# A change to a kernel

A Trainium2 kernel in raw Bass. Each change is traced through the code before it is run; then its result is given, and at the end why.

## The inputs

From the reference program:

~~~python
D_MODEL = 1024
BATCH = 1
SEQ = 512
DEPTH = 1
DEC_BATCH = 8
DEC_SEQ = 8
PAST_LEN = 4096
PAGE_SIZE = 128
H_R = 4
DK_R = 128
DV_R = 256
QK_R = H_R * DK_R
V_R = H_R * DV_R
H_M = 4
DH_M = 256
W_M = H_M * DH_M
CONV_W = 4
N_KEYS = 128
N_EXPERTS = N_KEYS * N_KEYS
P_HEADS = 8
P_DKEY = 256
P_HALF = P_DKEY // 2
P_TOPK = 16
P_BLOCK = 256
CHUNK = 128
ROPE_BASE = 10000.0
EPS = 1e-6
IN_SIZES = (QK_R, QK_R, V_R, V_R, W_M, W_M, W_M, H_M, H_M, D_MODEL, D_MODEL)
IN_WIDTH = 2 * QK_R + 2 * V_R + 3 * W_M + 2 * H_M + 2 * D_MODEL
kernel_name = 'hybrid_retention_mlstm_peer_step'
_drawn_inputs = setup_inputs
def setup_inputs(seed: int = 0) -> dict:
    key = jax.random.key(seed)
    ks = jax.random.split(key, 32)
    f32 = jnp.float32
    def nrm(k, shape, scale):
        return jax.random.normal(k, shape, f32) * scale
    def gain(k, shape):
        return 1.0 + 0.01 * jax.random.normal(k, shape, f32)
    return {
        'x_prompt': nrm(ks[0], (BATCH, SEQ, D_MODEL), 1.0),
        'x_sample': nrm(ks[1], (DEC_BATCH, DEC_SEQ, D_MODEL), 1.0),
        'state_ret': nrm(ks[2], (DEPTH, DEC_BATCH, H_R, DK_R, DV_R), 2.0),
        'state_mlstm_C': nrm(ks[3], (DEPTH, DEC_BATCH, H_M, DH_M, DH_M), 0.5),
        'state_mlstm_n': nrm(ks[4], (DEPTH, DEC_BATCH, H_M, DH_M), 0.5),
        'state_mlstm_m': nrm(ks[5], (DEPTH, DEC_BATCH, H_M), 1.0),
        'state_conv': nrm(ks[6], (DEPTH, DEC_BATCH, CONV_W - 1, W_M), 1.0),
        'norm1_g': gain(ks[7], (DEPTH, D_MODEL)),
        'w_in': nrm(ks[8], (DEPTH, D_MODEL, IN_WIDTH), D_MODEL ** -0.5),
        'b_i': nrm(ks[9], (DEPTH, H_M), 0.1),
        'b_f': 3.0 + nrm(ks[10], (DEPTH, H_M), 0.5),
        'conv_w': nrm(ks[11], (DEPTH, CONV_W, W_M), 0.5),
        'conv_b': nrm(ks[12], (DEPTH, W_M), 0.02),
        'w_mq': nrm(ks[13], (DEPTH, H_M, DH_M, DH_M), DH_M ** -0.5),
        'w_mk': nrm(ks[14], (DEPTH, H_M, DH_M, DH_M), DH_M ** -0.5),
        'ret_norm_g': gain(ks[15], (DEPTH, H_R, DV_R)),
        'mlstm_norm_g': gain(ks[16], (DEPTH, H_M, DH_M)),
        'w_br': nrm(ks[17], (DEPTH, V_R, D_MODEL), V_R ** -0.5),
        'w_bm': nrm(ks[18], (DEPTH, W_M, D_MODEL), W_M ** -0.5),
        'w_out': nrm(ks[19], (DEPTH, D_MODEL, D_MODEL), D_MODEL ** -0.5),
        'norm2_g': gain(ks[20], (DEPTH, D_MODEL)),
        'w_pq': nrm(ks[21], (DEPTH, D_MODEL, P_HEADS * P_DKEY), D_MODEL ** -0.5),
        'sub_keys1': nrm(ks[22], (DEPTH, N_KEYS, P_HALF), P_HALF ** -0.5),
        'sub_keys2': nrm(ks[23], (DEPTH, N_KEYS, P_HALF), P_HALF ** -0.5),
        'expert_u': nrm(ks[24], (DEPTH, N_EXPERTS, D_MODEL), D_MODEL ** -0.5),
        'expert_v': nrm(ks[25], (DEPTH, N_EXPERTS, D_MODEL), P_HEADS ** -0.5),
        'norm_f_g': gain(ks[26], (D_MODEL,)),
    }
def setup_inputs(seed=0):
    import zlib
    import numpy as np
    out = dict(_drawn_inputs(seed))
    spreads = {}
    factors = {'ret_norm_g': 25.065, 'mlstm_norm_g': 28.388, 'norm2_g': 12.685, 'norm_f_g': 31.276}
    for name, (base, spread) in spreads.items():
        noise = np.random.default_rng([zlib.crc32(name.encode()), seed]).standard_normal(out[name].shape)
        drawn = base * np.exp(spread * noise) if base else spread * noise
        out[name] = __import__('jax').numpy.asarray(drawn.astype(out[name].dtype))
    for name, factor in factors.items():
        out[name] = (out[name] * factor).astype(out[name].dtype)
    return out
~~~

## The kernel

This version passes the check below. Parts that the changes do not touch are left out, as marked.

~~~python
import math
import numpy as np
import concourse.bass as bass
from concourse import mybir
from contextlib import ExitStack
F32 = mybir.dt.float32
F32R = mybir.dt.float32r
U32 = mybir.dt.uint32
ACT = mybir.ActivationFunctionType
ALU = mybir.AluOpType
AX = mybir.AxisListType.X
P = 128
D = 1024
KD = D // P
SEQ = 512
NB = 8
TS = 8
NS = NB * TS
NCH = SEQ // P
NT = NCH + 1
TOK = SEQ + NS
HALF_TOK = TOK // 2
PAST = 4096
H = 4
DK = 128
DV = 256
DH = 256
CW = 4
QK_R = H * DK
V_R = H * DV
PH = 8
NKEY = 128
TOPK = 16
# ... lines 34 to 38 left out
GRP = 512
C_QKVG = 0
C_XM = 2 * QK_R + 2 * V_R
C_VM = C_XM + D
C_IF = C_XM + 3 * D
# ... lines 44 to 50 left out
def _tables():
    t = {}
    lg = _log_gamma()
    half = DK // 2
# ... lines 55 to 63 left out
    scale = np.float32(DK ** -0.5)
# ... lines 65 to 94 left out
    where, at, parts = {}, 0, []
# ... lines 96 to 107 left out
        self.upper, self.upper_words = None, 0
    def set_upper(self, tensor, words):
        self.upper, self.upper_words = tensor, words
    def take(self, *shape, at=None):
        n = int(np.prod(shape))
        if at is None and self.top < self.words < self.top + n:
            self.top = self.words
        a = self.top if at is None else at
        if at is None:
            self.top += n
        if a < self.words:
            assert a + n <= self.words, (a, n, self.words)
            v = self.tensor[:, a:a + n]
        else:
            a -= self.words
            assert a + n <= self.upper_words, (a, n, self.upper_words)
            v = self.upper[:, a:a + n]
        if len(shape) == 1:
            return v
        names = "abcd"[:len(shape)]
        return v.rearrange("p (" + " ".join(names) + ") -> p " + " ".join(names),
                           **{k: s for k, s in zip(names[1:], shape[1:])})
class Chain:
    def __init__(self, eng, sem):
        self.eng, self.sem, self.n = eng, sem, 0
# ... lines 133 to 136 left out
def rows(c):
    return P if c < NCH else NS
# ... lines 139 to 142 left out
class SplitProducts:
    UK = 2
    U = KD // UK
    def __init__(self, sem, prefix, xs, ws, wf, nf, products):
        self.xs, self.ws, self.wf, self.nf, self.products = xs, ws, wf, nf, products
        self.arrived = [sem(f"{prefix}_w_arrived{i}") for i in range(nf)]
        self.hi, self.lo, self.steps = sem(prefix + "_split_hi"), sem(prefix + "_split_lo"), sem(prefix + "_steps")
# ... lines 150 to 155 left out
    def product_done(self, g, j):
        return self.start(g) + self.U - 1 + j + 1
    def load(self, sp, g, u, first, weight):
        if not first or u >= self.nf:
            sp.wait_ge(self.lo, self.U * g + (u + 1 - self.nf))
        sp.dma_start(self.wf[:, u % self.nf], weight[:, u * self.UK:(u + 1) * self.UK, :]).then_inc(self.arrived[u % self.nf], 16)
    def split_hi(self, act, g, u, first, x=None):
        act.wait_ge(self.arrived[u % self.nf], 16 * ((self.U // self.nf) * g + (u // self.nf + 1)))
        if u >= 2:
            act.wait_ge(self.steps, self.unit_done(g, u - 2))
        elif not first:
            act.wait_ge(self.steps, self.unit_done(g - 1, self.U - 2 + u))
        k = slice(u * self.UK, (u + 1) * self.UK)
        if x is not None:
            act.activation(self.xs[:, 0, k, :], x[:, k, :], ACT.Copy)
        act.activation(self.ws[:, u % 2, 0], self.wf[:, u % self.nf], ACT.Copy).then_inc(self.hi, 1)
    def split_lo(self, dve, g, u, x=None):
        dve.wait_ge(self.hi, self.U * g + (u + 1))
        k = slice(u * self.UK, (u + 1) * self.UK)
        if x is not None:
            dve.tensor_tensor(self.xs[:, 1, k, :], x[:, k, :], self.xs[:, 0, k, :].bitcast(F32), ALU.subtract)
        dve.tensor_tensor(self.ws[:, u % 2, 1], self.wf[:, u % self.nf], self.ws[:, u % 2, 0].bitcast(F32),
                          ALU.subtract).then_inc(self.lo, 1)
    def multiply(self, pe, g, bank, token_major, free):
        passes = ((0, 0), (0, 1), (1, 0))
        for u in range(self.U):
            pe.wait_ge(self.lo, self.U * g + (u + 1))
            for j in range(NT if token_major else GRP // P):
                if u == 0:
                    free(j)
                for kk in range(self.UK):
                    k = u * self.UK + kk
                    for xp, wp in passes:
                        flags = dict(start=k == 0 and xp + wp == 0, stop=k == KD - 1 and xp == 1)
                        w = self.ws[:, u % 2, wp, kk]
                        if token_major:
                            ins = pe.matmul(bank[j][0:rows(j), :], self.xs[:, xp, k, j * P:j * P + rows(j)], w, **flags)
                        else:
                            for half in range(2):
                                ins = pe.matmul(bank[2 * j + half][:, 0:HALF_TOK], w[:, j * P:(j + 1) * P],
                                                self.xs[:, xp, k, half * HALF_TOK:(half + 1) * HALF_TOK], **flags)
                if u == self.U - 1:
                    ins.then_inc(self.steps, 1)
            if u < self.U - 1:
                ins.then_inc(self.steps, 1)
def program(nc, I, O, upto=9):
    with ExitStack() as ctx:
        LOWER = NTAB + len(COLS) * KD + 4 * KD * TOK + NT * H * (DH + 1) + NT * D + NT * 2 * H
        UPPER = 53200 - LOWER
        SPLIT = 2 * KD * TOK + 2 * 2 * SplitProducts.UK * GRP
        A = Arena(ctx.enter_context(nc.sbuf_tensor("lower", [P, LOWER], F32)), LOWER)
        bank = [ctx.enter_context(nc.psum_tensor(f"bank{i}", [P, GRP], F32)) for i in range(8)]
        tab = A.take(NTAB)
        T = {k: tab[:, a:a + n] for k, (a, n) in _WHERE.items()}
        cols = A.take(len(COLS), KD)
        col = {k: cols[:, i, :] for i, k in enumerate(COLS)}
        xnT = A.take(KD, TOK)
        yrT = A.take(KD, TOK)
        BASE = A.top
        held = []
        def sem(name):
            held.append(nc.alloc_semaphore(name=name))
            return held[-1]
        def give_back():
# ... lines 220 to 227 left out
        env = dict(nc=nc, I=I, O=O, A=A, bank=bank, T=T, tab=tab, cols=cols, col=col, xnT=xnT, yrT=yrT, sem=sem)
        def plain_upper(stack, name):
            A.set_upper(stack.enter_context(nc.sbuf_tensor(name, [P, UPPER], F32)), UPPER)
        def split_upper(stack, name):
            A.set_upper(stack.enter_context(nc.sbuf_tensor(name, [P, UPPER - SPLIT], F32)), UPPER - SPLIT)
            xs = stack.enter_context(nc.sbuf_tensor(name + "_x_split", [P, 2 * KD * TOK], F32R))
            ws = stack.enter_context(nc.sbuf_tensor(name + "_w_split", [P, 2 * 2 * SplitProducts.UK * GRP], F32R))
            env["xs"] = xs[:, :].rearrange("p (s k t) -> p s k t", s=2, k=KD)
            env["ws"] = ws[:, :].rearrange("p (r s k c) -> p r s k c", r=2, s=2, k=SplitProducts.UK)
        proj = A.take(NT, 2 * QK_R + 2 * V_R)
        PROJ_END = A.top
        with ExitStack() as upper:
            split_upper(upper, "upper1")
            norm_and_retention_projection(env, proj)
        A.top = PROJ_END
        with ExitStack() as upper:
            plain_upper(upper, "upper2")
            retention(env, proj)
        if upto <= 2:
            return
        A.top = BASE
        v = A.take(NT, H, DH + 1)
        o = A.take(NT, D)
        kT = A.take(KD, TOK)
        qT = A.take(KD, TOK)
# ... lines 253 to 259 stand in the diff
        A.top = LOWER
        with ExitStack() as upper:
            plain_upper(upper, "upper4")
            mlstm(env, v, o, kT, qT, gates)
        hmT = qT
        if upto <= 4:
            return
        give_back()
        A.top = BASE
        x1 = A.take(NT, D)
        xn2 = A.take(NT, D)
        with ExitStack() as upper:
            split_upper(upper, "upper5")
            A.top = LOWER
            xn2T = merge_and_norm(env, hmT, kT, x1, xn2)
            if upto <= 5:
                return
            A.top = BASE + 2 * NT * D
            scores = A.take(NGRP, 2 * NKEY, at=BASE - 2 * KD * TOK)
            query_scores(env, xn2, xn2T, scores)
        A.top = BASE + 2 * NT * D
        with ExitStack() as upper:
            plain_upper(upper, "upper7")
            experts(env, x1, xn2, scores)
def transpose_tile(pe, src, ident, banks, n, last_sem, before=None):
    for half in range(2):
        if before:
            before(half)
        for j in range(4):
            k = half * 4 + j
            ins = pe.transpose(banks[half][:, j * P:j * P + n], src[0:n, k * P:(k + 1) * P], ident[0:n, 0:n])
        ins.then_inc(last_sem, 1)
def quarter(b, n):
    return b[:, :].rearrange("p (k t) -> p k t", k=4)[:, :, 0:n]
def norm_and_retention_projection(env, proj):
    nc, I, A, T, bank, sem = (env[k] for k in ("nc", "I", "A", "T", "bank", "sem"))
    xnT, col = env["xnT"], env["col"]
    NF = 4
    wf = A.take(NF, SplitProducts.UK, GRP)
    ms = A.take(NT, 1)
    x, junk = proj[:, :, 0:D], proj[:, 0, D:2 * D]
    NG = proj.shape[2] // GRP
    split = SplitProducts(sem, "p1", env["xs"], env["ws"], wf, NF, NT)
    U = split.U
    tables, loaded = sem("p1_tables"), sem("p1_x_loaded")
    squares, roots, normed = sem("p1_squares"), sem("p1_roots"), sem("p1_normed")
    turned, kept = sem("p1_turned"), sem("p1_kept")
    copied, own = sem("p1_copied"), sem("p1_own")
    w_in = I["w_in"].rearrange("(k p) c -> p k c", p=P)
    with nc.Block() as block:
        @block.sync
        def _(sp):
            sp.dma_start(x[:, 0:NCH, :], I["x_prompt"].rearrange("(t p) d -> p t d", p=P)).then_inc(loaded, 16)
            sp.dma_start(x[0:NS, NCH, :], I["x_sample"]).then_inc(loaded, 16)
            sp.dma_start(env["tab"], I["tables"]).then_inc(tables, 16)
            sp.dma_start(env["cols"].rearrange("p a b -> p (a b)"), I["cols"]).then_inc(tables, 16)
# ... lines 316 to 321 left out
        def _(act):
# ... lines 323 to 329 left out
            for c in range(NT):
                n = rows(c)
                act.activation(ms[0:n, c, :], ms[0:n, c, :], ACT.Sqrt, bias=EPS, scale=1.0 / D).then_inc(roots, 1)
            def copy_out(g):
                for c in range(NT):
                    n = rows(c)
                    act.wait_ge(split.steps, split.product_done(g, c))
                    act.activation(proj[0:n, c, bass.ds(g * GRP, GRP)], bank[c][0:n, :], ACT.Copy).then_inc(copied, 1)
            act.wait_ge(kept, 2 * NT)
# ... lines 339 to 347 left out
        def _(dve):
# ... lines 349 to 355 left out
            for c in range(NT):
                n = rows(c)
                for half in range(2):
                    dve.wait_ge(turned, 2 * c + half + 1)
                    k = 4 * half
                    dve.tensor_tensor(xnT[:, k:k + 4, c * P:c * P + n], quarter(bank[6 + half], n),
                                      bc(col["norm1_g"][:, k:k + 4], P, 4, n), ALU.mult).then_inc(kept, 1)
            dve.wait_ge(kept, 2 * NT)
# ... lines 364 to 369 left out
        def _(pe):
            pe.wait_ge(tables, 32)
            for c in range(NT):
                pe.wait_ge(normed, c + 1)
                def free(half, c=c):
                    if c:
                        pe.wait_ge(kept, 2 * (c - 1) + half + 1)
                transpose_tile(pe, x[:, c, :], T["ident"], bank[6:8], rows(c), turned, free)
            split.multiply(pe, 0, bank, True, lambda c: None)
            with pe.Fori(1, NG) as g:
                split.multiply(pe, g, bank, True, lambda c: pe.wait_ge(copied, NT * (g - 1) + (c + 1)))
def retention(env, proj):
    nc, I, O, A, T, bank, sem = (env[k] for k in ("nc", "I", "O", "A", "T", "bank", "sem"))
# ... lines 383 to 385 left out
    qT, kT, qdT = A.take(H, P), A.take(H, P), A.take(H, P)
# ... lines 387 to 401 left out
    masked, stored = sem("p2_masked"), sem("p2_stored")
    UNITS = 2 * H
    with nc.Block() as block:
        @block.sync
        def _(sp):
            for h in range(H):
                sp.dma_start(SS[:, h], I["state_ret"].rearrange("b h k v -> h k b v")[h]).then_inc(states, 16)
            sp.wait_ge(new_state, NCH * H)
            sp.dma_start(O["ret_p"].rearrange("h k v -> k h v"), S).then_inc(stored, 16)
            for h in range(H):
                sp.wait_ge(new_state, NCH * H + NB * (h + 1))
                sp.dma_start(O["ret_s"].rearrange("b h k v -> h k b v")[h], SS[:, h]).then_inc(stored, 16)
            sp.wait_ge(stored, 16 * (H + 1))
        @block.scalar
        def _(act):
            for c in range(NT):
                n = rows(c)
                g = proj[0:n, c, 2 * QK_R + V_R:]
                act.activation(g, g, ACT.Silu).then_inc(silu, 1)
            for c in range(NT):
# ... lines 422 to 426 left out
                act.activation(qT[:, :, 0:n], quarter(bank[0], n), ACT.Copy).then_inc(q_out, 1)
                act.wait_ge(turned, 2 * c + 2)
                act.activation(kT[:, :, 0:n], quarter(bank[1], n), ACT.Copy).then_inc(k_out, 1)
                act.wait_ge(var, c + 1)
                act.activation(rstd[0:n, :], mv[0:n, :, 1], ACT.Sqrt, bias=EPS).then_inc(root, 1)
        @block.vector
        def _(dve):
            chain = Chain(dve, own)
            for c in range(NT):
                n = rows(c)
                sample = c == NCH
# ... lines 438 to 469 left out
                if not sample:
                    dve.wait_ge(kv, c + 1)
                    dve.wait_ge(ydone, c + 1)
                    for h in range(H):
                        src = bank[5 + h // 2][:, (h % 2) * DV:(h % 2 + 1) * DV]
                        if c == 0:
                            dve.tensor_copy(S[:, h], src).then_inc(new_state, 1)
# ... lines 477 to 479 left out
                else:
                    dve.wait_ge(ydone, c + 1)
                    for u in range(UNITS):
                        dve.wait_ge(kv, NCH + u + 1)
                        for j in range(4):
                            h, b = u // 2, (u % 2) * 4 + j
                            src = bank[5 + j // 2][:, (j % 2) * DV:(j % 2 + 1) * DV]
# ... lines 487 to 511 left out
        def _(pe):
            for c in range(NT):
                n = rows(c)
                sample = c == NCH
# ... lines 516 to 549 left out
                if not sample:
# ... lines 551 to 560 left out
                                            proj[0:n, c, 2 * QK_R + h * DV:2 * QK_R + (h + 1) * DV], start=True, stop=True)
                        ins.then_inc(kv, 1)
                pe.wait_ge(yn, c + 1)
                for half in range(2):
                    if c or half:
                        pe.wait_ge(ykept, 2 * c + half)
                    for j in range(4):
                        k = half * 4 + j
                        ins = pe.transpose(bank[7][:, j * P:j * P + n], y[0:n].rearrange("p h v -> p (h v)")[:, k * P:(k + 1) * P],
                                           T["ident"][0:n, 0:n])
                    ins.then_inc(yturned, 1)
def token_tiles_of(half):
    if half == 0:
        return [(0, HALF_TOK, False)]
    return [(HALF_TOK, SEQ - HALF_TOK, False), (SEQ, NS, True)]
def mlstm_projection(env, v, o, kT, qT, gates):
# ... lines 577 to 624 stand in the diff
            sp.wait_ge(stored, 32)
# ... lines 626 to 656 stand in the diff
            dve.memset(gates.rearrange("p c g -> p (c g)"), 0.0)
            dve.memset(v[:, :, :, DH], 1.0)
            dve.memset(xm[:, :, 0:PAD], 0.0).then_inc(cleared, 1)
            dve.wait_ge(past_turned, 1)
            dve.tensor_copy(xs[:, :, :, 0:PAD],
# ... lines 662 to 669 stand in the diff
                    w = col[f"conv_w{i}"][:, j:j + 1]
                    for out, src in ((out_p, xm[:, j, i:i + SEQ]), (out_s, xs[:, j, :, i:i + TS])):
                        if i == 0:
                            ins = dve.tensor_scalar(out, src, w, col["conv_b"][:, j:j + 1], ALU.mult, ALU.add)
                        else:
                            ins = dve.scalar_tensor_tensor(out=out, in0=src, scalar=w, in1=out, op0=ALU.mult, op1=ALU.add)
                    if j == KD - 1 and i == CW - 1:
# ... lines 677 to 685 stand in the diff
            dve.tensor_tensor(gates[0:NS, NCH, :], bank[7][0:NS, NCH * 2 * H:NT * 2 * H], bias[0:NS], ALU.add).then_inc(if_kept, 1)
# ... lines 687 to 696 stand in the diff
            n = NB * PAD
# ... lines 698 to 749 stand in the diff
    NE = DH + 1
    lf, a, b = A.take(NT, H), A.take(NT, H), A.take(NT, H)
    sp_ = A.take(NT, H)
    m_prev = A.take(2, H)
    m_last = A.take(2, H)
    top_, mb, u, w_prev, floor_ = A.take(H), A.take(2 * H), A.take(H), A.take(H), A.take(H)
    expo, wkd = A.take(2 * H), A.take(2 * H)
    den = A.take(H)
    stats, mv, rstd = A.take(H, 6), A.take(H, 2), A.take(H)
    dA, dM, dW = A.take(H, P), A.take(H, P), A.take(H, P)
    tmp, prob = A.take(H, P), A.take(H, P)
    qh, kw, yb = A.take(H, 2, P), A.take(H, DH), A.take(H, NE)
    Cp = A.take(H, 2, NE)
    Cs = A.take(2, NB, 2 * NE).rearrange("p s b (e n) -> p s b e n", e=2)
    qz = A.take(2, NB, NS)
    n_rows = A.take(DH)
    nT_in, nT_out = A.take(2, NB * H), A.take(2, H + NB * H)
    decm, decB = A.take(NB, H), A.take(NB, H)
    kz = A.take(NB, DH, at=0)
    names = ("small loads0 loads1 stored stored_h0 stored_h1 absolute lf_in lf_done b_done a_done own act_own diagA bcA mx diagM "
             "w_en diagW picked bcM bcW scores kturned expo wkd masked dwT probs qh kw y ycopied kv C_new var root ydone "
             "yturned hm qz kz decm dec_done dec_in n_turned n_in n_out n_out_turned n_out_rows n_col ml").split()
    S = {x: sem("p4_" + x) for x in names}
    C_dram = I["state_C"].rearrange("b h (e p) v -> h p b e v", p=P)
    C_out = O["C_s"].rearrange("b h (e p) v -> h p b e v", p=P)
    qTv = qT.rearrange("p (h e) t -> p h e t", h=H)
    with nc.Block() as block:
        @block.sync
        def _(sp):
            def load(h):
                for e in range(2):
                    sp.dma_start(Cs[:, h % 2, :, e, 0:DH], C_dram[h][:, :, e, :]).then_inc(S[f"loads{h % 2}"], 16)
            sp.dma_start(n_rows[0:NB * H, :], I["state_n"]).then_inc(S["small"], 16)
            for s in range(NB):
                sp.dma_start(m_prev[s * TS:(s + 1) * TS, 1, :], I["state_m"][s:s + 1, :].broadcast_to([TS, H])).then_inc(S["small"], 16)
# ... lines 785 to 787 left out
            for e in range(2):
                sp.dma_start(O["C_p"].rearrange("h (e p) v -> e p h v", p=P)[e], Cp[:, :, e, 0:DH]).then_inc(S["stored"], 16)
            for h in range(H):
                sp.wait_ge(S["n_col"], h + 1)
                for e in range(2):
                    sp.dma_start(C_out[h][:, :, e, :], Cs[:, h % 2, :, e, 0:DH]).then_inc(S[f"stored_h{h % 2}"], 16)
# ... lines 794 to 797 left out
            sp.dma_start(O["n_p"], n_rows[0:H, :]).then_inc(S["stored"], 16)
            sp.dma_start(O["n_s"], n_rows[H:H + NB * H, :]).then_inc(S["stored"], 16)
            sp.dma_start(O["m_p"], m_last[0:1, 0, :]).then_inc(S["stored"], 16)
            sp.dma_start(O["m_s"], m_last[0:NS:TS, 1, :]).then_inc(S["stored"], 16)
            sp.wait_ge(S["stored"], 16 * 6)
# ... lines 803 to 805 left out
        def _(act):
# ... lines 807 to 810 left out
            act.activation(sp_, sp_, ACT.Ln, bias=1.0).then_inc(S["absolute"], 1)
            for c in range(NT):
# ... lines 813 to 815 left out
                act.activation(floor_[0:n], mb[0:n, H:2 * H], ACT.Exp, scale=-1.0).then_inc(S["w_en"], 1)
# ... lines 817 to 819 left out
                for h in range(H):
                    act.activation(tmp[0:n, h, 0:n], tmp[0:n, h, 0:n], ACT.Exp, bias=a[0:n, c, h:h + 1]).then_inc(S["dwT"], 1)
                if c:
                    act.wait_ge(S["ydone"], c)
                for h in range(H):
                    act.wait_ge(S["y"], H * c + h + 1)
                    act.activation(yb[0:n, h], bank[6 + h % 2][0:n, 0:NE], ACT.Copy).then_inc(S["ycopied"], 1)
                act.wait_ge(S["var"], c + 1)
                act.activation(rstd[0:n, :], mv[0:n, :, 1], ACT.Sqrt, bias=EPS).then_inc(S["root"], 1)
        @block.vector
        def _(dve):
# ... lines 831 to 835 left out
            dve.wait_ge(S["small"], 16 * (NB + 1))
# ... lines 837 to 845 left out
            for c in range(NT):
                n = rows(c)
                sample = c == NCH
# ... lines 849 to 890 left out
                for half in range(2):
                    dve.wait_ge(S["kturned"], 2 * c + half + 1)
                    dve.tensor_tensor(kw[0:n, 2 * half:2 * half + 2], bank[4 + half][0:n, :].rearrange("p (h e) -> p h e", h=2),
                                      bc(wkd[0:n, 2 * half:2 * half + 2], n, 2, DH), ALU.mult).then_inc(S["kw"], 1)
# ... lines 895 to 907 left out
                else:
# ... lines 909 to 917 left out
                    for h in range(H):
# ... lines 919 to 935 left out
                        dve.tensor_copy(n_out_v[:, :, :, h], Cs[:, h % 2, :, :, DH].rearrange("p b e -> p e b")).then_inc(S["n_col"], 1)
                    dve.wait_ge(S["n_out_turned"], 1)
                    dve.tensor_copy(n_rows[0:H + NB * H, :], bank[3][0:H + NB * H, 0:DH]).then_inc(S["n_out_rows"], 1)
# ... lines 939 to 957 left out
                dve.tensor_tensor(oc, yb[0:n, :, 0:DH], oc, ALU.mult).then_inc(S["ydone"], 1)
# ... lines 959 to 964 left out
        def _(pe):
            pe.wait_ge(S["small"], 16 * (NB + 1))
# ... lines 967 to 977 left out
            for c in range(NT):
                n = rows(c)
                sample = c == NCH
# ... lines 981 to 1057 left out
def merge_and_norm(env, hmT, kT, x1, xn2):
    nc, I, A, T, bank, sem = (env[k] for k in ("nc", "I", "A", "T", "bank", "sem"))
    xnT, yrT = env["xnT"], env["yrT"]
    XG = D // GRP
    NF = 4
    NB4 = GRP // P
    wf = A.take(NF, SplitProducts.UK, GRP)
# ... lines 1065 to 1070 left out
    w_in = I["w_in"].rearrange("(k p) c -> p k c", p=P)
# ... lines 1072 to 1075 left out
    GATES, BRANCHES = XG * 2, XG * 4
    NG = XG * len(kinds)
    split = SplitProducts(sem, "p5", env["xs"], env["ws"], wf, NF, [NB4] * BRANCHES + [NT] * XG)
    U = split.U
# ... lines 1080 to 1083 left out
    def weight(g):
        return kinds[g // XG][0][:, :, (g % XG) * GRP:(g % XG + 1) * GRP]
    def operand(g):
        return kinds[g // XG][1] if g in (0, GATES, GATES + XG, BRANCHES) else None
    with nc.Block() as block:
        @block.sync
        def _(sp):
            for g in range(NG):
                for u in range(U):
                    split.load(sp, g, u, g == 0, weight(g))
                if g == 0:
                    sp.dma_start(x1[:, 0:NCH, :], I["x_prompt"].rearrange("(t p) d -> p t d", p=P)).then_inc(xin, 16)
                    sp.dma_start(x1[0:NS, NCH, :], I["x_sample"]).then_inc(xin, 16)
                    sp.dma_start(g_row, I["norm2_row"].broadcast_to([P, D])).then_inc(row, 16)
        @block.scalar
        def _(act):
            def gates(g):
                for b in range(NB4):
                    act.wait_ge(split.steps, split.product_done(g, b))
# ... lines 1103 to 1106 left out
            for g in range(NG):
                for u in range(U):
                    if g == BRANCHES:
                        act.wait_ge(merge, min(NB4 * XG, 2 * (u + 1)))
# ... lines 1111 to 1120 left out
            for c in range(NT):
                n = rows(c)
                act.activation(ms[0:n, c, :], ms[0:n, c, :], ACT.Sqrt, bias=EPS, scale=1.0 / D).then_inc(roots, 1)
            for c in range(NT):
                n = rows(c)
                for half in range(2):
                    act.wait_ge(turned, 2 * c + half + 1)
                    act.activation(xn2T[:, 4 * half:4 * half + 4, c * P:c * P + n], quarter(bank[5 + half], n), ACT.Copy).then_inc(xn2T_in, 1)
        @block.vector
        def _(dve):
            chain = Chain(dve, own)
            def times_branch(g):
                which = (g - GATES) // XG
                for b in range(NB4):
                    dve.wait_ge(split.steps, split.product_done(g, b))
                    dve.wait_ge(sig, (which * XG + g % XG) * NB4 + b + 1)
# ... lines 1137 to 1140 left out
            def add_branches(g):
                for b in range(NB4):
                    k = (g % XG) * NB4 + b
                    dve.wait_ge(gated, XG * NB4 + k + 1)
                    dve.tensor_tensor(merged[:, k], merged[:, k], branch[1][:, k], ALU.add).then_inc(merge, 1)
            def add_x(g):
                for c in range(NT):
                    n = rows(c)
                    dve.wait_ge(split.steps, split.product_done(g, c))
# ... lines 1150 to 1175 left out
        def _(pe):
            for g in range(NG):
                def free(j, g=g):
                    if g == 0:
                        return
                    if g <= GATES:
                        pe.wait_ge(sig, NB4 * (g - 1) + j + 1)
                    elif g < BRANCHES:
                        pe.wait_ge(gated, NB4 * (g - 1 - GATES) + j + 1)
                    elif g == BRANCHES:
                        pe.wait_ge(gated, NB4 * (g - 1 - GATES) + j // 2 + 1)
                    else:
                        pe.wait_ge(x1_in, j + 1)
# ... lines 1189 to 1196 left out
def query_scores(env, xn2, xn2T, scores):
    nc, I, A, bank, sem = (env[k] for k in ("nc", "I", "A", "bank", "sem"))
    NQ = 2 * PH
    GQ = GRP // P
    NG = NQ // GQ
    qpT = A.take(NQ, TOK)
    keys = A.take(2, NKEY)
    NF = 4
    wf = A.take(NF, SplitProducts.UK, GRP)
    split = SplitProducts(sem, "p6", env["xs"], env["ws"], wf, NF, GQ)
    U = split.U
    loaded, kept, scored, stored, moved = (sem("p6_" + n) for n in ("keys", "kept", "scored", "stored", "moved"))
    w_pq = I["w_pq"].rearrange("(k p) c -> p k c", p=P)
    with nc.Block() as block:
        @block.sync
        def _(sp):
            for u in range(U):
                split.load(sp, 0, u, True, w_pq[:, :, 0:GRP])
            sp.dma_start(keys[:, 0], I["keys1"]).then_inc(loaded, 16)
# ... lines 1216 to 1267 left out
def experts(env, x1, xn2, scores):
    nc, I, O, A, T, bank, sem = (env[k] for k in ("nc", "I", "O", "A", "T", "bank", "sem"))
# ... lines 1270 to 1285 left out
    at, at_f, found = A.take(2, TOPK), A.take(2, TOPK), A.take(2, TOPK)
# ... lines 1287 to 1293 left out
    own, squares, roots, y_done, stored = (sem("p7_" + n) for n in ("own", "squares", "roots", "y", "stored"))
# ... lines 1295 to 1509 left out
OUTS = {
# ... lines 1511 to 1532 left out
def kernel(**inputs):
# ... lines 1534 to 1537 left out
    I = {k[3:]: nc.dram_tensor(k, v.shape, mybir.dt.from_np(v.dtype), kind="ExternalInput").ap() for k, v in arrays.items()}
    O = {k: nc.dram_tensor(f"out_{k}", s, F32, kind="ExternalOutput").ap() for k, s in OUTS.items()}
# ... lines 1540 to 1542 left out
~~~

## The check

Each version is built for the chip and then run in the instruction-level simulator with its race detector on. The run must end, and the outputs must be finite and agree with the reference within bounds. A version can fail by a data race, a semaphore race, a deadlock, NaN or inf, wrong values, a read of memory that it has not written, or a refusal by the build. The simulator fills memory that was never written with NaN and refuses most reads of bytes that still belong to an earlier tile. The race detector takes semaphore waits and drains, with what follows from them, as order. Queue order serves between TensorE's matmuls and transposes, except in the row-tile case below; on another engine it does not order a compute instruction's write after an earlier compute instruction's read, whatever the distance. It also counts as data races, when nothing orders them, two engines on one PSUM bank and 32-partition quadrant, reads included; two matmuls from different row tiles of one tiling mode into one bank and quadrant; and two Pool instructions in which different Q7 cores both read or both write the same 16 partitions, the cores being counted from each operand's start partition. A wait on an engine's compute instruction covers its earlier compute instructions. Most reads of SBUF or PSUM bytes last written under another tensor's name are refused, padding included.

## Change 1, to the kernel above

~~~diff
--- before.py
+++ after.py
@@ -253,7 +253,7 @@
         gates = A.take(NT, 2 * H)
         assert A.top == LOWER
         with ExitStack() as upper:
-            plain_upper(upper, "upper3")
+            split_upper(upper, "upper3")
             mlstm_projection(env, v, o, kT, qT, gates)
         if upto <= 3:
             return
@@ -577,48 +577,46 @@
     nc, I, O, A, T, bank, sem = (env[k] for k in ("nc", "I", "O", "A", "T", "bank", "sem"))
     xnT, col = env["xnT"], env["col"]
     PAD = CW - 1
-    xm = A.take(KD, PAD + SEQ)
+    xm = kT.rearrange("p k t -> p (k t)")[:, 0:KD * (PAD + SEQ)].rearrange("p (k t) -> p k t", k=KD)
     xs = A.take(KD, NB * (PAD + TS)).rearrange("p k (b t) -> p k b t", b=NB)
-    xcT = A.take(KD, TOK)
-    NW = 2
-    ring = A.take(NW, KD, GRP)
+    xcT = qT
+    NF = 2
+    wf = A.take(NF, SplitProducts.UK, GRP)
+    wqk = A.take(2, KD, DH)
     wif = A.take(KD, 2 * H)
     bias = A.take(2 * H)
-    past = A.take(D)
+    past = A.take(D, at=0)
     tails = A.take(KD, (NB + 1) * PAD)
     tail_rows = past
     NTAIL = (NB + 1) * PAD
-    small, weights = sem("p3_small"), [sem(f"p3_weights{i}") for i in range(NW)]
+    small, wqk_in = sem("p3_small"), sem("p3_wqk")
     past_turned, past_in, cleared = sem("p3_past_turned"), sem("p3_past_in"), sem("p3_cleared")
-    xm_done, xm_copied = sem("p3_xm_done"), sem("p3_xm_copied")
-    product, copied = sem("p3_product"), sem("p3_copied")
+    xm_copied, copied = sem("p3_xm_copied"), sem("p3_copied")
     if_done, if_kept = sem("p3_if_done"), sem("p3_if_kept")
     own, conv, act_out = sem("p3_own"), sem("p3_conv"), sem("p3_silu")
     tail_in, tail_turned, tail_out = sem("p3_tail_in"), sem("p3_tail_turned"), sem("p3_tail_out")
-    q_done, k_done, q_kept, k_kept, stored = (sem("p3_" + n) for n in ("q_done", "k_done", "q_kept", "k_kept", "stored"))
+    products_qk, q_kept, k_kept, stored = (sem("p3_" + n) for n in ("products_qk", "q_kept", "k_kept", "stored"))
     w_in = I["w_in"].rearrange("(k p) c -> p k c", p=P)
     NG = 3 * D // GRP
     XG = D // GRP
-    wq = ring[:, 0].rearrange("p k c -> p (k c)")[:, 0:KD * DH].rearrange("p (k e) -> p k e", k=KD)
-    wk = ring[:, 1].rearrange("p k c -> p (k c)")[:, 0:KD * DH].rearrange("p (k e) -> p k e", k=KD)
+    NB4 = GRP // P
+    split = SplitProducts(sem, "p3", env["xs"], env["ws"], wf, NF, [NB4] * XG + [NT] * (NG - XG))
+    U = split.U
+    EH = DH // P
+    def weight(g):
+        return w_in[:, :, C_XM + g * GRP:C_XM + (g + 1) * GRP]
     with nc.Block() as block:
         @block.sync
         def _(sp):
-            for g in range(NW):
-                sp.dma_start(ring[:, g], w_in[:, :, C_XM + g * GRP:C_XM + (g + 1) * GRP]).then_inc(weights[g], 16)
             sp.dma_start(past[0:NB * PAD, :], I["state_conv"]).then_inc(small, 16)
-            sp.dma_start(wif, w_in[:, :, C_IF:C_IF + 2 * H]).then_inc(small, 16)
-            sp.dma_start(bias, I["bias"].broadcast_to([P, 2 * H])).then_inc(small, 16)
-            for g in range(NW):
-                sp.wait_ge(xm_done, 8 * (g + 1))
-                sp.dma_start(ring[:, g], w_in[:, :, C_VM + g * GRP:C_VM + (g + 1) * GRP]).then_inc(weights[g], 16)
-            for g in range(NW):
-                sp.wait_ge(product, NT * (g + 1))
-                sp.dma_start(ring[:, g], w_in[:, :, C_VM + (NW + g) * GRP:C_VM + (NW + g + 1) * GRP]).then_inc(weights[g], 16)
-            sp.wait_ge(product, NT * 3)
-            sp.dma_start(wq, I["w_mq"].rearrange("h (k p) e -> p (h k) e", p=P)).then_inc(weights[0], 16)
-            sp.wait_ge(product, NT * 4)
-            sp.dma_start(wk, I["w_mk"].rearrange("h (k p) e -> p (h k) e", p=P)).then_inc(weights[1], 16)
+            for g in range(NG):
+                for u in range(U):
+                    split.load(sp, g, u, g == 0, weight(g))
+                if g == 0:
+                    sp.dma_start(wif, w_in[:, :, C_IF:C_IF + 2 * H]).then_inc(small, 16)
+                    sp.dma_start(bias, I["bias"].broadcast_to([P, 2 * H])).then_inc(small, 16)
+                    sp.dma_start(wqk[:, 0], I["w_mq"].rearrange("h (k p) e -> p (h k) e", p=P)).then_inc(wqk_in, 16)
+                    sp.dma_start(wqk[:, 1], I["w_mk"].rearrange("h (k p) e -> p (h k) e", p=P)).then_inc(wqk_in, 16)
             sp.wait_ge(tail_out, 2)
             sp.dma_start(O["conv_p"], tail_rows[0:PAD, :]).then_inc(stored, 16)
             sp.dma_start(O["conv_s"], tail_rows[PAD:NTAIL, :]).then_inc(stored, 16)
@@ -626,31 +624,42 @@
         @block.scalar
         def _(act):
             act.wait_ge(cleared, 1)
-            for j in range(KD):
-                for half in range(2):
-                    act.wait_ge(xm_done, 2 * j + half + 1)
-                    for t0, m, sample in token_tiles_of(half):
-                        src = bank[2 * (j % 2) + half][:, t0 - half * HALF_TOK:t0 - half * HALF_TOK + m]
-                        if sample:
-                            act.activation(xs[:, j, :, PAD:], src.rearrange("p (b t) -> p b t", b=NB), ACT.Copy).then_inc(xm_copied, 1)
-                        else:
-                            act.activation(xm[:, j, PAD + t0:PAD + t0 + m], src, ACT.Copy).then_inc(xm_copied, 1)
-            for g in range(NG - XG):
+            def copy_xm(g):
+                for b in range(NB4):
+                    j = g * NB4 + b
+                    act.wait_ge(split.steps, split.product_done(g, b))
+                    for half in range(2):
+                        for t0, m, sample in token_tiles_of(half):
+                            src = bank[2 * b + half][:, t0 - half * HALF_TOK:t0 - half * HALF_TOK + m]
+                            if sample:
+                                act.activation(xs[:, j, :, PAD:], src.rearrange("p (b t) -> p b t", b=NB), ACT.Copy).then_inc(xm_copied, 1)
+                            else:
+                                act.activation(xm[:, j, PAD + t0:PAD + t0 + m], src, ACT.Copy)
+            def copy_out(g):
                 for c in range(NT):
                     n = rows(c)
-                    act.wait_ge(product, NT * g + c + 1)
-                    if g < XG:
-                        act.activation(v[0:n, c, 2 * g:2 * g + 2, 0:DH], bank[c][0:n, :].rearrange("p (h e) -> p h e", h=2),
+                    act.wait_ge(split.steps, split.product_done(g, c))
+                    if g < 2 * XG:
+                        h = 2 * (g - XG)
+                        act.activation(v[0:n, c, h:h + 2, 0:DH], bank[c][0:n, :].rearrange("p (h e) -> p h e", h=2),
                                        ACT.Copy).then_inc(copied, 1)
                     else:
-                        act.activation(o[0:n, c, (g - XG) * GRP:(g - XG + 1) * GRP], bank[c][0:n, :], ACT.Sigmoid).then_inc(copied, 1)
-            act.wait_ge(conv, 1)
-            act.activation(xcT.rearrange("p k t -> p (k t)"), xcT.rearrange("p k t -> p (k t)"), ACT.Silu).then_inc(act_out, 1)
-            for u in range(2 * KD):
-                k, half = u // 2, u % 2
-                act.wait_ge(q_done, u + 1)
-                act.activation(qT[:, k, half * HALF_TOK:(half + 1) * HALF_TOK], bank[half][:, 0:HALF_TOK], ACT.Copy,
-                               scale=DH ** -0.5).then_inc(q_kept, 1)
+                        act.activation(o[0:n, c, (g - 2 * XG) * GRP:(g - 2 * XG + 1) * GRP], bank[c][0:n, :], ACT.Sigmoid).then_inc(copied, 1)
+            for g in range(NG):
+                for u in range(U):
+                    split.split_hi(act, g, u, g == 0, xnT if g == 0 else None)
+                    if u == 0 and g:
+                        (copy_xm if g <= XG else copy_out)(g - 1)
+                    if u == 0 and g == NG - 1:
+                        act.wait_ge(conv, 1)
+                        act.activation(xcT.rearrange("p k t -> p (k t)"), xcT.rearrange("p k t -> p (k t)"), ACT.Silu).then_inc(act_out, 1)
+            copy_out(NG - 1)
+            for h in range(H):
+                act.wait_ge(products_qk, h + 1)
+                for i in range(2 * EH):
+                    e, half = i // 2, i % 2
+                    act.activation(qT[:, EH * h + e, half * HALF_TOK:(half + 1) * HALF_TOK], bank[i][:, 0:HALF_TOK], ACT.Copy,
+                                   scale=DH ** -0.5).then_inc(q_kept, 1)
         @block.vector
         def _(dve):
             chain = Chain(dve, own)
@@ -662,8 +671,8 @@
                             bank[5][:, 0:KD * NB * PAD].rearrange("p (k b t) -> p k b t", k=KD, b=NB)).then_inc(past_in, 1)
             dve.wait_ge(past_in, 1)
             dve.wait_ge(cleared, 1)
-            for j in range(KD):
-                dve.wait_ge(xm_copied, 3 * (j + 1))
+            def convolve(j):
+                dve.wait_ge(xm_copied, j + 1)
                 out_p = xcT[:, j, 0:SEQ]
                 out_s = xcT[:, j, SEQ:].rearrange("p (b t) -> p b t", b=NB)
                 for i in range(CW):
@@ -677,9 +686,16 @@
                         ins.then_inc(conv, 1)
                     else:
                         chain.then(ins)
-            tv = tails.rearrange("p k (b t) -> p k b t", t=PAD)
-            dve.tensor_copy(tv[:, :, 0, :], xm[:, :, SEQ:SEQ + PAD])
-            dve.tensor_copy(tv[:, :, 1:, :], xs[:, :, :, TS:TS + PAD]).then_inc(tail_in, 1)
+            for g in range(NG):
+                for u in range(U):
+                    split.split_lo(dve, g, u, xnT if g == 0 else None)
+                    if XG <= g < 2 * XG and u % 2:
+                        for b in range(2):
+                            convolve((g - XG) * NB4 + 2 * (u // 2) + b)
+                if g == 2 * XG - 1:
+                    tv = tails.rearrange("p k (b t) -> p k b t", t=PAD)
+                    dve.tensor_copy(tv[:, :, 0, :], xm[:, :, SEQ:SEQ + PAD])
+                    dve.tensor_copy(tv[:, :, 1:, :], xs[:, :, :, TS:TS + PAD]).then_inc(tail_in, 1)
             dve.wait_ge(if_done, 1)
             dve.tensor_tensor(gates[:, 0:NCH, :], bank[7][:, 0:NCH * 2 * H].rearrange("p (c g) -> p c g", c=NCH),
                               mid(bias, NCH, P, NCH, 2 * H), ALU.add)
@@ -687,10 +703,11 @@
             for half in range(2):
                 dve.wait_ge(tail_turned, half + 1)
                 dve.tensor_copy(tail_rows[0:NTAIL, half * GRP:(half + 1) * GRP], bank[5 + half][0:NTAIL, :]).then_inc(tail_out, 1)
-            for u in range(2 * KD):
-                k, half = u // 2, u % 2
-                dve.wait_ge(k_done, u + 1)
-                dve.tensor_copy(kT[:, k, half * HALF_TOK:(half + 1) * HALF_TOK], bank[2 + half][:, 0:HALF_TOK]).then_inc(k_kept, 1)
+            for h in range(H):
+                dve.wait_ge(products_qk, h + 1)
+                for i in range(2 * EH):
+                    e, half = i // 2, i % 2
+                    dve.tensor_copy(kT[:, EH * h + e, half * HALF_TOK:(half + 1) * HALF_TOK], bank[4 + i][:, 0:HALF_TOK]).then_inc(k_kept, 1)
         @block.tensor
         def _(pe):
             pe.wait_ge(small, 48)
@@ -698,52 +715,47 @@
             for k in range(KD):
                 ins = pe.transpose(bank[5][:, k * n:(k + 1) * n], past[0:n, k * P:(k + 1) * P], T["ident"][0:n, 0:n])
             ins.then_inc(past_turned, 1)
-            for j in range(KD):
-                if j % 4 == 0:
-                    pe.wait_ge(weights[j // 4], 16)
-                for half in range(2):
-                    if j >= 2:
-                        pe.wait_ge(xm_copied, 3 * (j - 2) + (1, 3)[half])
-                    for k in range(KD):
-                        ins = pe.matmul(bank[2 * (j % 2) + half][:, 0:HALF_TOK], ring[:, j // 4, k, (j % 4) * P:(j % 4 + 1) * P],
-                                        xnT[:, k, half * HALF_TOK:(half + 1) * HALF_TOK], start=k == 0, stop=k == KD - 1)
-                    ins.then_inc(xm_done, 1)
-            pe.wait_ge(xm_copied, 3 * KD)
-            for c in range(NT):
-                m = rows(c)
-                for k in range(KD):
-                    ins = pe.matmul(bank[7][0:m, c * 2 * H:(c + 1) * 2 * H], xnT[:, k, c * P:c * P + m], wif[:, k, :],
-                                    start=k == 0, stop=k == KD - 1)
-            ins.then_inc(if_done, 1)
-            for g in range(NG - XG):
-                pe.wait_ge(weights[g % NW], 16 * (g // NW + 2))
-                for c in range(NT):
-                    m = rows(c)
-                    if g:
-                        pe.wait_ge(copied, NT * (g - 1) + c + 1)
-                    for k in range(KD):
-                        ins = pe.matmul(bank[c][0:m, :], xnT[:, k, c * P:c * P + m], ring[:, g % NW, k, :], start=k == 0, stop=k == KD - 1)
-                    ins.then_inc(product, 1)
             pe.wait_ge(past_in, 1)
+            for g in range(NG):
+                def free(j, g=g):
+                    if 1 <= g < XG:
+                        pe.wait_ge(xm_copied, NB4 * (g - 1) + j + 1)
+                    elif g == XG:
+                        pe.wait_ge(xm_copied, NB4 * (g - 1) + j // 2 + 1)
+                    elif g > XG:
+                        pe.wait_ge(copied, NT * (g - 1 - XG) + j + 1)
+                split.multiply(pe, g, bank, g >= XG, free)
+                if g == XG:
+                    pe.wait_ge(xm_copied, KD)
+                    for c in range(NT):
+                        m = rows(c)
+                        for k in range(KD):
+                            ins = pe.matmul(bank[7][0:m, c * 2 * H:(c + 1) * 2 * H], xnT[:, k, c * P:c * P + m], wif[:, k, :],
+                                            start=k == 0, stop=k == KD - 1)
+                    ins.then_inc(if_done, 1)
             pe.wait_ge(tail_in, 1)
             for half in range(2):
                 for j in range(4):
                     ins = pe.transpose(bank[5 + half][0:NTAIL, j * P:(j + 1) * P], tails[:, half * 4 + j, :], T["ident"])
                 ins.then_inc(tail_turned, 1)
             pe.wait_ge(act_out, 1)
-            pe.wait_ge(copied, NT * (NG - XG))
-            for g in range(2):
-                pe.wait_ge(weights[g], 16 * 4)
-            for u in range(2 * KD):
-                k, half = u // 2, u % 2
-                h, e = k // 2, k % 2
-                for w, b0, done, kept in ((wq, 0, q_done, q_kept), (wk, 2, k_done, k_kept)):
-                    if u >= 2:
-                        pe.wait_ge(kept, u - 1)
-                    for d in range(2):
-                        ins = pe.matmul(bank[b0 + half][:, 0:HALF_TOK], w[:, 2 * h + d, e * P:(e + 1) * P],
-                                        xcT[:, 2 * h + d, half * HALF_TOK:(half + 1) * HALF_TOK], start=d == 0, stop=d == 1)
-                    ins.then_inc(done, 1)
+            pe.wait_ge(wqk_in, 32)
+            pe.wait_ge(if_kept, 1)
+            for h in range(H):
+                for s, kept in ((0, q_kept), (1, k_kept)):
+                    for i in range(2 * EH):
+                        e, half = i // 2, i % 2
+                        if h:
+                            pe.wait_ge(kept, 2 * EH * (h - 1) + i + 1)
+                        else:
+                            if 4 * s + i < NT:
+                                pe.wait_ge(copied, NT * (NG - 1 - XG) + 4 * s + i + 1)
+                            elif 4 * s + i < 7:
+                                pe.wait_ge(tail_out, 4 * s + i - 4)
+                        for d in range(EH):
+                            ins = pe.matmul(bank[4 * s + i][:, 0:HALF_TOK], wqk[:, s, EH * h + d, e * P:(e + 1) * P],
+                                            xcT[:, EH * h + d, half * HALF_TOK:(half + 1) * HALF_TOK], start=d == 0, stop=d == EH - 1)
+                ins.then_inc(products_qk, 1)
 def mlstm(env, v, o, kT, qT, gates):
     nc, I, O, A, T, bank, sem = (env[k] for k in ("nc", "I", "O", "A", "T", "bank", "sem"))
     col = env["col"]
~~~

### Trace

1. Hunks in the diff's order.
 - Arena: `plain_upper` becomes `split_upper` for "upper3", which creates two F32R tensors and shrinks the upper arena by SPLIT words.
 - Buffers: `xm` moves onto `kT`, `xcT` onto `qT`, and `past` to lower words 0..1023. `ring` is replaced by `wf` (NF = 2) and `wqk`. `split`, `wqk_in` and `products_qk` are new; `weights`, `xm_done`, `product`, `q_done` and `k_done` go.
 - Sync: `past` first, then `split.load` for 6 groups. `wif`, `bias` and `wqk` are issued after the four loads of g = 0.
 - Scalar: `split_hi` is interleaved with `copy_xm`, `copy_out` and the Silu, then q copies from banks 0..3.
 - Vector: `split_lo` is interleaved with `convolve`, then tails, gates and tail rows, then k copies from banks 4..7.
 - Tensor: transposes of `past` into bank 5, six `multiply` groups, gate products in bank 7, tail transposes in 5 and 6, and q/k products over all eight banks.

2. Space.
 - The new upper takes are xs 8·88 = 704, wf 2·2·512 = 2048, wqk 2·8·256 = 4096, wif 64, bias 8 and tails 8·27 = 216, in all 7136 words.
 - SPLIT is 2·8·576 + 2·2·2·512 = 13312.
 - LOWER is NTAB + 8·len(COLS) + 18432 + 5140 + 5120 + 40, so the arena has 11156 − NTAB − 8·len(COLS) words. NTAB and COLS are in left-out lines, so the total cannot be formed and no refusal can be derived.
 - `xm` needs 8·515 = 4120 words of the 4608 in `kT`, which fits.

3. Does `past` at 0 overwrite a live table? The tab slice starts at word 0. In the next phase `kz = A.take(NB, DH, at=0)` already covers words 0..2047. `T["ident"]` is still used by the tail transposes, and its offset is in left-out lines. The printed lines show no failure.

4. Start of the sync queue, by hand. U = KD // UK = 4.
 - `past` is sent and adds 16 to `small`.
 - g = 0, u = 0 and u = 1: `first` is true and u < nf = 2, so there is no wait. Two weight units go out.
 - g = 0, u = 2: the guard `if not first or u >= self.nf:` is true, so the queue executes `sp.wait_ge(self.lo, self.U * g + (u + 1 - self.nf))`, that is `lo` >= 1.
 - `wif` and `bias`, the other two increments of `small`, come after u = 3, which itself needs `lo` >= 2.
 - So `small` can show only 16 until Vector has incremented `lo` twice.

5. Who increments `lo`? Only `split_lo`, on Vector. Before its `for g in range(NG)` loop, Vector runs three memsets, then `dve.wait_ge(past_turned, 1)`, the copy out of bank 5 and `dve.wait_ge(past_in, 1)`. Defining `convolve` issues nothing. The first `split_lo` therefore lies behind `past_turned` >= 1.

6. Who increments `past_turned`? Tensor does, on the last transpose of `past`. The first line of its block is the unchanged `pe.wait_ge(small, 48)`, so it needs past, wif and bias all landed: 16 + 16 + 16.

7. Do these close a loop? Sync at u = 2 needs `lo` >= 1. Vector gives that only after `past_turned` >= 1. Tensor gives that only after `small` >= 48, while Sync has issued only 16 of it and holds the other 32 behind the u = 2 wait. Could Scalar break it? `split_hi` at g = 0 increments only `hi` (after `cleared`, which Vector does give); it reaches 2 and then Scalar waits for `arrived[0]` >= 32, which is the blocked load. Nothing else in the block increments `small`, `past_turned` or `lo`. Each engine's sequencer takes its stream in order, so no later DMA passes the wait. The loop is closed on every schedule.

8. Do the other users of `SplitProducts` avoid this? Phases 1, 5 and 6 take NF = 4, so all four first-group loads go out without waiting on `lo`. The removed sync block also issued `past`, `wif` and `bias` before any wait, so `small` reached 48 unconditionally. Both protections are gone only here.

9. Overlay of `kT`. Vector's k copies wait `products_qk`. Tensor issues those products after `tail_in` and `act_out`, and the `tail_in` increment follows the last reads of `xm`. Ordered.

10. Overlay of `qT`. The q copies of head h write k tiles 2h and 2h+1 after `products_qk` >= h+1, and only head h reads those tiles of `xcT`. The increment sits on the last k product of the head, and matmuls complete in program order, so the q products are covered too. Closed.

11. Banks for h = 0. Banks 0..4 wait `copied` >= 5·4 + index + 1, that is 21..25, against 5·5 = 25 in all. Banks 5 and 6 wait `tail_out` 1 and 2, and bank 7 follows `if_kept`. Closed.

12. Bank handover at g = XG = 2. `free(j)` waits `xm_copied` >= 4 + j//2 + 1, so token-major banks 0..4 wait for 5, 5, 6, 6, 7, matching banks 2b and 2b+1. The gate products wait for 8. Closed. At g = 0 `pe.wait_ge(past_in, 1)` frees bank 5.

13. Weighing. The cycle of steps 4 to 7 is certain and is met at the start of the mLSTM projection, before its first matmul. The overlays and bank handovers hold on the printed lines, and the space sum stays open. The forecast is that Sync, Vector, Tensor and then Scalar stop for ever in phase 3: a deadlock.

Verdict before the run: it deadlocks (chance of passing: 2 in 100).

### Result

The version deadlocked.

~~~text
DeadlockException: Deadlock detected!
simulate(): machine quiescent with 22 timeline(s) still parked — deadlock:
  Core 0: DVE waits for PE, PE waits for SP, SP waits for DVE.
  The program has branches, so an instruction said to be still to come may never run.
  Core 0: DVE is stuck at I-1547 (TensorCopy, kernel.py:670): p3_past_turned (Sem139) is 0 and must be >= 1. PE I-1744 (Matmult, 
~~~

## Trying a fix

Steps 4 to 7 found this loop. DVE's wait for p3_past_turned (Sem139), at 0 against 1, is step 5; PE waiting for SP is `pe.wait_ge(small, 48)`; SP waiting for DVE is the `lo` wait. The message is cut at PE. The `wif` and `bias` loads must precede that wait.

~~~diff
--- before.py
+++ after.py
@@ -610,10 +610,10 @@
         def _(sp):
             sp.dma_start(past[0:NB * PAD, :], I["state_conv"]).then_inc(small, 16)
+            sp.dma_start(wif, w_in[:, :, C_IF:C_IF + 2 * H]).then_inc(small, 16)
+            sp.dma_start(bias, I["bias"].broadcast_to([P, 2 * H])).then_inc(small, 16)
             for g in range(NG):
                 for u in range(U):
                     split.load(sp, g, u, g == 0, weight(g))
                 if g == 0:
-                    sp.dma_start(wif, w_in[:, :, C_IF:C_IF + 2 * H]).then_inc(small, 16)
-                    sp.dma_start(bias, I["bias"].broadcast_to([P, 2 * H])).then_inc(small, 16)
                     sp.dma_start(wqk[:, 0], I["w_mq"].rearrange("h (k p) e -> p (h k) e", p=P)).then_inc(wqk_in, 16)
                     sp.dma_start(wqk[:, 1], I["w_mk"].rearrange("h (k p) e -> p (h k) e", p=P)).then_inc(wqk_in, 16)
~~~

All three increments of `small` are now issued before any wait on Sync, so it reaches 48, `past_turned` follows and Vector gets to `split_lo`. The loads' targets, the counts and the space stay the same, and `wqk` is needed only after the groups. The main risk is a fault hidden behind the deadlock: `past` at word 0 may cover a table still needed, which left-out lines decide; the `kz` overlay suggests that it does not. Chance of passing: 88 in 100.

The patched version passed the check.

The run confirms that the deadlock is gone and that nothing it hid fails the check; the patched version was not run on a chip. The patch cures the fault without a new wait. It gives up a little of the new load order: `wif` and `bias` now go ahead of the first weight units. Tensor's `pe.wait_ge(small, 48)` is another place to mend: the transposes of `past` need neither load, so it could be split.

## Why change 1 failed

The deciding rule comes from the code: each engine runs its waits in program order, so an increment issued behind a wait cannot help to meet that wait. Before the change, Sync issued all three loads of `small` ahead of its first wait.

A chip would hang too (not run): the Trainium skill's page on debugging hangs lists an unsatisfiable set of semaphore waits as a cause.

The trace in hindsight. The forecast was right, by the true cause; steps 4 to 7 decided it.

Step 11 is false where it says "5·4 + index + 1, that is 21..25, against 5·5 = 25 in all". The wait is `NT * (NG - 1 - XG) + 4 * s + i + 1` with NG = 6 and XG = 2, so 16..20. `copied` receives 5 increments in each of groups 2 to 5, 20 in all. The bank handover still closes.

Steps 2 and 3 rested on left-out lines. The first run already settles that the space suffices, since the build went through. The pass of the patched version shows that `past` at word 0 harms nothing the check sees.

To carry over. When a load queue gains a ring wait, list each DMA issued behind that wait and check that the increment which frees the ring does not depend on that DMA's own increment, directly or through another engine, as Vector here depended on `small` >= 48 through Tensor. Check above all a shared count such as `small` >= 48 when the ring is shallower (here `NF = 2`) than the units loaded first.
